# A change to a kernel

A Trainium2 kernel in raw Bass. Each change is traced through the code before it is run; then its result is given, and at the end why.

## The inputs

From the reference program:

~~~python
D_MODEL = 1024
BATCH = 1
SEQ = 512
DEPTH = 2
GRID_W = 64
CTX_LEN = 256
EPS = 1e-6
NEG = -1e30
Q_BLOCK = 128
ROPE_DIM = 64
ROPE_THETA = 10000.0
A_HEADS = 8
A_KV_HEADS = 2
A_HEAD_DIM = ROPE_DIM
A_WINDOW = 128
B_HEADS = 4
B_HEAD_DIM = ROPE_DIM
C_HEADS = 4
C_Q_RANK = 256
C_KV_RANK = 128
C_NOPE_DIM = 128
C_ROPE_DIM = ROPE_DIM
C_V_DIM = 128
D_HEADS = 8
D_HEAD_DIM = 64
D_WIN_ROWS = 8
D_WIN_COLS = 16
MIX_EVEN = A_HEADS * A_HEAD_DIM + B_HEADS * 2 * B_HEAD_DIM
MIX_ODD = C_HEADS * C_V_DIM + D_HEADS * D_HEAD_DIM
EVEN_SPLITS = (A_HEADS * A_HEAD_DIM, A_KV_HEADS * A_HEAD_DIM, A_KV_HEADS * A_HEAD_DIM, B_HEADS * 2 * B_HEAD_DIM, B_HEADS * 2 * B_HEAD_DIM, B_HEADS * 2 * B_HEAD_DIM, MIX_EVEN)
ODD_SPLITS = (C_Q_RANK, C_KV_RANK, C_ROPE_DIM, D_HEADS * D_HEAD_DIM, D_HEADS * D_HEAD_DIM, D_HEADS * D_HEAD_DIM, MIX_ODD)
IN_EVEN = sum(EVEN_SPLITS)
IN_ODD = sum(ODD_SPLITS)
HEAD_DIM = 64
LRU_WIDTH = 512
LRU_BLOCKS = 8
LRU_BLOCK = LRU_WIDTH // LRU_BLOCKS
def setup_inputs(seed=0):
    out = dict(first_inputs(seed))
    for name, value in second_inputs(seed + 1).items():
        if name != "x":
            out[name + "_2"] = value
    return out
def setup_inputs(seed=0):
    import zlib
    import numpy as np
    out = dict(_drawn_inputs(seed))
    spreads = {}
    factors = {'ev_norm_g': 6.452,
     'ev_b_ada': 2.707,
     'ev_a_sink': 8.0,
     'ev_b_lambda': 8.0,
     'ev_b_subln_g': 7.434,
     'od_norm_g': 8.0,
     'od_b_ada': 4.064,
     'od_c_q_norm_g': 8.0,
     'od_c_kv_norm_g': 8.0,
     'od_d_rpb': 8.0,
     'l0_norm_mix_2': 3.319,
     'l0_norm_ffn_2': 4.245,
     'l0_mod_b_2': 3.597,
     'l0_conv_b_2': 8.0,
     'l0_lru_ba_2': 8.0,
     'l0_lru_bx_2': 8.0,
     'l0_cmp_pe_k_2': 8.0,
     'l0_cmp_w1_k_2': 4.308,
     'l0_cmp_w2_k_2': 4.307,
     'l1_norm_mix_2': 5.349,
     'l1_norm_ffn_2': 4.345,
     'l1_mod_b_2': 5.687}
    for name, (base, spread) in spreads.items():
        noise = np.random.default_rng([zlib.crc32(name.encode()), seed]).standard_normal(out[name].shape)
        drawn = base * np.exp(spread * noise) if base else spread * noise
        out[name] = jnp.asarray(drawn.astype(out[name].dtype))
    for name, factor in factors.items():
        out[name] = (out[name] * factor).astype(out[name].dtype)
    return out
~~~

## The kernel

This version passes the check below. Parts that the changes do not touch are left out, as marked.

~~~python
from contextlib import ExitStack
import numpy as np
import concourse.bass as bass
from concourse import mybir
F32 = mybir.dt.float32
ALU = mybir.AluOpType
ACT = mybir.ActivationFunctionType
AXX = mybir.AxisListType.X
NEG = -1e30
LOW = -3e38
EPS = 1e-6
# ... lines 12 to 17 stand in the diff
    at = 0
    for name, n in (("c", 8), ("cc", 8), ("c2", 8), ("ev_g", 8), ("od_g", 8), ("l0m_g", 8), ("l0f_g", 8),
# ... lines 20 to 29 left out
class Queue:
    def __init__(self, sem, serial=False):
        self.sem = sem
# ... lines 33 to 37 left out
    def wait(self, after):
        for sem, value in after:
            if self.seen.get(sem.name, 0) < value:
                self.seen[sem.name] = value
                self.items.append((lambda e, s=sem, v=value: e.wait_ge(s, v)))
    def add(self, fn, after=(), sig=True):
        self.wait(after)
        if self.serial and self.n:
            self.wait([self.now()])
# ... lines 47 to 50 left out
        self.items.append(lambda e: fn(e).then_inc(self.sem, 1))
        return (self.sem, self.n)
    def now(self):
        return (self.sem, self.n)
# ... lines 55 to 57 left out
def mm(q, out, lhsT, rhs, start, stop, after=(), sig=False):
    q.mmn = q.mmn + 1
    return q.add(lambda e: e.matmul(out, lhsT, rhs, start=start, stop=stop, skip_group_check=True), after, sig)
def tr(q, out, in_, ident, after=(), sig=False):
    q.mmn = q.mmn + 1
    return q.add(lambda e: e.transpose(out, in_, ident), after, sig)
def tt(q, out, a, b, op, after=()):
    return q.add(lambda e: e.tensor_tensor(out, a, b, op), after)
# ... lines 66 to 69 left out
def stt(q, out, a, s, b, op0, op1, after=()):
    return q.add(lambda e: e.scalar_tensor_tensor(out=out, in0=a, scalar=s, in1=b, op0=op0, op1=op1), after)
def cp(q, out, a, after=()):
    return q.add(lambda e: e.tensor_copy(out, a), after)
# ... lines 74 to 77 left out
def ms(q, out, value, after=()):
    return q.add(lambda e: e.memset(out, value), after)
def rec(q, out, a, after=()):
    return q.add(lambda e: e.reciprocal(out, a), after)
def program(nc, A, out_d):
    ctx = ExitStack()
    with ctx:
        def sb(name, n):
            return ctx.enter_context(nc.sbuf_tensor(name, [128, n], F32))
        def sem(name):
            return ctx.enter_context(nc.semaphore(name))
        X = sb("X", 6144)
        H = sb("H", 6144)
        GB = sb("GB", 6144 + 9984)
        RING = sb("RING", NRING * 2048)
        ADA = sb("ADA", NADA * 1024)
        WK = sb("WK", 7680)
# ... lines 95 to 101 left out
        pe, av, dv = (Queue(sem(n)) for n in ("s_pe", "s_act", "s_dve"))
        po = Queue(sem("s_pool"), serial=True)
        sp = Queue(sem("s_sp"))
# ... lines 105 to 107 left out
        def dma(s, out, in_, after=(), q=sp):
            q.wait(after)
            q.items.append(lambda e: e.dma_start(out, in_).then_inc(s, 16))
            dma_count[s.name] = dma_count.get(s.name, 0) + 16
            return (s, dma_count[s.name])
# ... lines 113 to 128 left out
        def Xt(t, a=0, b=1024):
            return X[:, t * 1024 + a:t * 1024 + b]
        def Ht(k, a=0, b=768):
            return H[:, k * 768 + a:k * 768 + b]
        def Gt(k, a=0, b=768):
            return GB[:, k * 768 + a:k * 768 + b]
        def Bg(a, b):
            return GB[:, 6144 + a:6144 + b]
        def bank(i, a=0, b=512):
            return PS[:, i * 512 + a:i * 512 + b]
        bank_free = [[] for _ in range(8)]
        bank_at = [0]
        bank_set = [list(range(8))]
        def next_bank():
            bank_at[0] += 1
            return bank_set[0][bank_at[0] % len(bank_set[0])]
        s_c = sem("s_c")
        dma(s_c, VC[:, :], A["vec"])
        dma(s_c, CN[:, :], A["const"])
        sk = small(8)
        blam = WK[:, 7000:7256]
        def brow(ap, n):
# ... lines 151 to 181 stand in the diff
            ring_at[0] += 1
            s, n = i % NRING, plan[i][2]
            ap = RING[:, s * 2048:s * 2048 + n].rearrange("p (k n) -> p k n", k=k)
            return ap, ring_tok[i], i
        def ring_give(i, readers):
            ring_load(i + NRING, readers)
        cond = {}
        cond_t = {}
        for key in ("c", "cc", "c2"):
            th, s = small(8), small(8)
            a = act(av, th, vec(key, 0, 8), ACT.Tanh, scale=0.5, after=const_t)
            b = stt(dv, s, th, 1.0, vec(key, 0, 8), ALU.add, ALU.mult, after=[a])
            cond_t[key] = ts(dv, s, s, 0.5, None, ALU.mult, after=[b])
            cond[key] = s
        ada_sem = [sem(f"s_a{i}") for i in range(NADA)]
        s_bias = [sem("s_bias0"), sem("s_bias1")]
# ... lines 198 to 205 left out
        for st, (w, c0, cds, g) in stages.items():
            for grp in range(6):
                for j in range(2):
# ... lines 209 to 221 stand in the diff
            i = 0
            for st, (w, c0, cds, g) in stages.items():
                for grp in range(6):
# ... lines 225 to 228 left out
                    for n, cd in enumerate(cds):
                        a = ACC[:, n * 512:(n + 1) * 512]
                        t = ms(po, a, 0.0, after=acc_free[n])
                        chain.append(dma(s_bias[n], a[0:1, :], A[w + "_b"][:, c0 + grp * 512:c0 + (grp + 1) * 512],
                                         after=[t]))
# ... lines 234 to 246 stand in the diff
                    yield
                    for n, cd in enumerate(cds):
                        a = ACC[:, n * 512:(n + 1) * 512]
                        b = next_bank()
                        if kind < 2:
                            for f in range(4):
                                t = mm(pe, bank(b, f, f + 1), a[:, f * 128:(f + 1) * 128], ones[:, 0:1], True, True,
                                       after=[done] + bank_free[b] + const_t, sig=(f == 3))
                            if kind == 0:
                                e = cp(dv, shiftv[st, cd][:, half * 4:half * 4 + 4], bank(b, 0, 4), after=[t])
                            else:
                                e = stt(dv, scalev[st, cd][:, half * 4:half * 4 + 4], bank(b, 0, 4), 1.0,
# ... lines 259 to 279 left out
        def bg_step(n=1):
            for _ in range(n):
                next(bg, None)
# ... lines 283 to 324 left out
        LOC, ALLT = ((0, 512),), ((0, 512), (512, 256))
        def proj_fm(W, wt, mt, segs, evac, ks=8, src=Ht, src_t=None):
            src_t = h_t if src_t is None else src_t
            for s0, n in segs:
                b = next_bank()
                for k in range(ks):
                    p = mm(pe, bank(b, 0, n), W[:, k, mt * 128:(mt + 1) * 128], src(k, s0, s0 + n), k == 0,
                           k == ks - 1, after=[wt] + src_t[k] + (bank_free[b] if k == 0 else []), sig=(k == ks - 1))
                bank_free[b] = evac(bank(b, 0, n), s0, n, p)
            return pe.now()
        def proj_tm(W, wt, c0, ncol, tiles, evac, ks=8, src=Ht, src_t=None):
# ... lines 336 to 349 left out
        def fm_copy(dst, log, begin):
            def f(ps, s0, n, p):
                e = ev_copy(dst(s0, s0 + n), ps, [p] + begin)
                log.append(e)
                return [e]
            return f
# ... lines 356 to 363 left out
        def rope_fm(dst, log, begin):
            def f(ps, s0, n, p):
# ... lines 366 to 376 left out
                s = tt(dv, dst(0, 512), bank(b), sinT, ALU.mult, after=[m] + begin)
                e = tt(dv, dst(0, 512), dst(0, 512), rc, ALU.add, after=[s, d])
# ... lines 379 to 383 left out
        def silu_g(dst, log, begin):
            def f(ps, s0, n, p):
                d = dst(s0, s0 + n)
                a = act(av, d, ps, ACT.Tanh, scale=0.5, after=[p] + begin)
                e = stt(dv, d, d, 1.0, ps, ALU.add, ALU.mult, after=[a])
                log.append(e)
                return [e]
# ... lines 391 to 396 stand in the diff
        qz_t = ms(po, QZ[:, :], 0.0)
        qz_free = [[], [], []]
        def attention(units, begin):
# ... lines 400 to 402 left out
            for b in range(3):
                P_free[b] = list(begin)
            for b in range(2):
                PT_free[b] = list(begin)
# ... lines 407 to 411 left out
            def scores(u):
# ... lines 413 to 429 left out
                for h in range(nh):
# ... lines 431 to 436 left out
                    for i, (col, w, pairs) in enumerate(pieces):
                        for j, (l, r) in enumerate(pairs):
                            p = mm(pe, PS[:, sb_[h] * 512 + col:sb_[h] * 512 + col + w], z if l is None else l, r,
                                   j == 0, j == len(pairs) - 1, after=need,
                                   sig=(i == len(pieces) - 1 and j == len(pairs) - 1))
                    S = PS[:, sb_[h] * 512 + c0:sb_[h] * 512 + c0 + nk]
                    mask = U["masks"][h]
                    m, nm, su, e0 = sm[:, h:h + 1], sm[:, 2 + h:3 + h], sm[:, 4 + h:5 + h], sm[:, 6 + h:7 + h]
                    if mask is not None:
# ... lines 446 to 451 left out
                        src = Pb(u, h, 0, nk)
                        for b in banks:
                            bank_free[b] = [t]
                    else:
                        t = dv.add(lambda e, S=S, mk=m: e.tensor_reduce(mk, S, AXX, ALU.max), [p] + SM_free[u % 4])
                        src = S
# ... lines 458 to 470 left out
            def weigh(u):
# ... lines 472 to 476 left out
                if U.get("sink") is not None:
                    need = [tt(dv, su, su, e0, ALU.add, after=need)]
                t = rec(dv, r, su, after=need)
                if U.get("gate") is not None:
                    t = tt(dv, r, r, U["gate"], ALU.mult, after=[t] + U["gate_t"])
                if U.get("valid"):
                    t = ts(dv, r, r, CN[:, C_VALID:C_VALID + 1], None, ALU.mult, after=[t])
                if U.get("diff"):
                    t = ts(dv, r[:, 1:2], r[:, 1:2], lamn, None, ALU.mult, after=[t, lam_t])
                    a = ts(dv, Pb(u, 0, 0, nk), Pb(u, 0, 0, nk), r[:, 0:1], None, ALU.mult, after=[t])
                    tokP[u] = [stt(dv, Pb(u, 0, 0, nk), Pb(u, 1, 0, nk), r[:, 1:2], Pb(u, 0, 0, nk), ALU.mult,
                                   ALU.add, after=[a])]
                else:
                    tokP[u] = [ts(dv, Pb(u, h, 0, nk), Pb(u, h, 0, nk), r[:, h:h + 1], None, ALU.mult, after=[t])
# ... lines 491 to 496 stand in the diff
                groups = []
# ... lines 498 to 503 left out
                for gi, g in enumerate(groups):
                    bk = next_bank()
                    kw = blocks[g[0]][2]
                    for j, i in enumerate(g):
                        h, col, _, V, O = blocks[i]
                        p = tr(pe, bank(bk, j * 128, (j + 1) * 128)[0:kw, :], Pb(u, h, col, col + kw), ident,
                               after=tokP[u] + bank_free[bk], sig=(j == len(g) - 1))
                    dst, src = PTb(u, g[0], 0, len(g) * 128)[0:kw, :], bank(bk, 0, len(g) * 128)[0:kw, :]
# ... lines 512 to 518 left out
            def products(u):
# ... lines 520 to 529 left out
                for z, i in enumerate(order):
# ... lines 531 to 533 left out
                    p = mm(pe, O, V, PTb(u, i, 0, 128)[0:kw, :], st, U["last"] and i == by[h][-1],
                           after=need + [PTtok[u][i]], sig=(z == len(order) - 1))
                    if z % 4 == 3:
                        yield
                PT_free[u % 2] = [p]
                if U.get("done"):
# ... lines 540 to 548 stand in the diff
                b = products(i - 3) if 0 <= i - 3 < n else iter(())
                going = True
# ... lines 551 to 556 left out
            bank_set[0] = list(range(8))
        def out_proj(name, tiles, slots, st, y_t, begin, each=None):
            Ws = [ring_take(name, 8) for _ in range(4)]
# ... lines 560 to 587 left out
        def final_norm(gname, begin, store=None):
            s_f = sem("s_" + gname)
# ... lines 590 to 600 left out
        s_store = [sem(f"s_st{t}") for t in range(4)]
# ... lines 602 to 612 left out
        gsub = small(1)
        gsub_t = ts(dv, gsub, vec("subln"), (1.0 - LAM_INIT) * 0.5, None, ALU.mult)
# ... lines 615 to 617 left out
        def col_norm(srcs, n, div):
            b, nt = next_bank(), n // 128
            r, i = cn_r[cn_n[0] % 2][:, 0:nt], cn_n[0] % 2
            cn_n[0] += 1
            for t in range(nt):
                for k, (sq, tok) in enumerate(srcs):
                    p = mm(pe, bank(b, t, t + 1), sq[:, t * 128:(t + 1) * 128], ones[:, 0:1], k == 0,
                           k == len(srcs) - 1, after=[tok] + bank_free[b] + const_t,
                           sig=(t == nt - 1 and k == len(srcs) - 1))
            e = ts(dv, r, bank(b, 0, nt), 1.0 / div, EPS, ALU.mult, ALU.add, after=[p] + cn_free[i])
            bank_free[b] = [e]
            e = tt(po, r, r, mhalf[:, 0:nt], ALU.pow, after=[e, mhalf_t])
            sq = srcs[0][0]
# ... lines 631 to 639 stand in the diff
        begin = mark()
        for t in range(6):
# ... lines 642 to 645 left out
        begin = mark()
        qa, ka, va = (lambda t, a, b: Bg(t * 768 + a, t * 768 + b)), (lambda a, b: Bg(3072 + a, 3072 + b)), 3840
        log = []
        for j in range(2):
# ... lines 650 to 656 stand in the diff
        proj_tm(W, wt, 128, 128, range(6), tm_copy(lambda t: Bg(va + t * 128, va + (t + 1) * 128), log, begin))
        ring_give(ci, [pe.now()])
        glog = []
        for j in range(4):
# ... lines 661 to 667 stand in the diff
        def pairs_of(Q, K, c_pieces):
            return dict(q=[Q(0), Q(1)], halves=[0, 1],
# ... lines 670 to 672 left out
        ylog = [[] for _ in range(8)]
# ... lines 674 to 724 left out
        begin = mark()
# ... lines 726 to 728 left out
        log = []
        for which in (qb, kb):
            for j in range(2):
# ... lines 732 to 744 stand in the diff
        htmp_free = [[], []]
        h_n = [0]
        def diff_done(t, s0, n, ob):
            def f(p):
                i = h_n[0] % 2
                h_n[0] += 1
# ... lines 751 to 762 stand in the diff
        for t in range(4):
            for s0, nq, kl in ((0, 4, [(0, 0, 512), (512, 512, 256)]), (512, 2, [(0, 512, 256)])):
                ob = o_bank()
                nk = sum(w for _, _, w in kl)
                for n in range(nq):
# ... lines 768 to 770 left out
                    units.append(dict(
                        **pairs_of(lambda h, t=t, n=n, s0=s0: half(qb(t, s0 + n * 128, s0 + n * 128 + 128), h),
                                       lambda k0, w, t=t: kb(t, k0, k0 + w), kl),
                        nk=nk, masks=[None] * 2, scale=0.125, pv=pv, diff=True, first=True, last=True,
                        after=ready, obanks=[ob], done=diff_done(t, s0, nq * 128, ob) if n == nq - 1 else None))
# ... lines 776 to 779 left out
        begin = mark()
# ... lines 781 to 787 left out
        begin = mark()
        cq = lambda k, a, b: WK[:, 2048 + k * 512 + a:2048 + k * 512 + b]
        ckv = lambda k, a, b: WK[:, 3072 + a:3072 + b]
        sqw = lambda k, a, b: WK[:, 3840 + k * 768 + a:3840 + k * 768 + b]
# ... lines 792 to 796 left out
        log = []
        W, wt, ci = ring_take("od_in1", 8)
        for m in range(2):
# ... lines 800 to 806 stand in the diff
        W, wt, ci = ring_take("od_in1", 8)
        log = []
        proj_fm(W, wt, 0, ALLT, fm_copy(lambda a, b: ckv(0, a, b), log, begin))
        ckv_log = list(log)
        proj_fm(W, wt, 1, ALLT, rope_fm(kr, log, begin))
        ring_give(ci, [pe.now()])
# ... lines 813 to 819 stand in the diff
        W, wt, ci = ring_take("od_qb", 2)
        for m in range(4):
            proj_fm(W, wt, m, LOC, fm_copy(lambda a, b, m=m: qn(m, a, b), log, begin), 2, cq, cq_t)
        for m in range(2):
            proj_fm(W, wt, 4 + m, LOC, rope_fm(lambda a, b, m=m: qr(m, a, b), log, begin), 2, cq, cq_t)
        ring_give(ci, [pe.now()])
        W, wt, ci = ring_take("od_kvb", 1)
        for m in range(4):
            proj_fm(W, wt, m, ALLT, fm_copy(lambda a, b, m=m: kn(m, a, b), log, begin), 1, ckv, ckv_t)
        proj_tm(W, wt, 512, 512, range(6), tm_copy(lambda t: Bg(vm + t * 512, vm + (t + 1) * 512), log, begin), 1,
                ckv, ckv_t)
        ring_give(ci, [pe.now()])
        glog = []
        for j in range(4):
# ... lines 834 to 840 stand in the diff
        ylog = [[] for _ in range(8)]
        units = []
        for h in range(4):
            ob = o_bank()
            for n in range(4):
# ... lines 846 to 850 left out
                def done(p, h=h, ob=ob):
                    e = stt(dv, Gt(h, 0, 512), bank(ob), 0.5, Gt(h, 0, 512), ALU.mult, ALU.mult, after=[p] + ready)
                    ylog[h].append(e)
# ... lines 854 to 860 left out
        begin = mark()
        s_e = [sem(f"s_e{i}") for i in range(6)]
# ... lines 863 to 865 left out
        def load_bias(h, begin, r=None):
            r = WK[:, h * 1024:(h + 1) * 1024] if r is None else r
            t = ms(po, r, 0.0, after=begin)
            for z in range(2):
                src = bass.AP(tensor=A["rpb"].tensor, offset=h * 593 + 16, ap=[[1, 64], [31, 15], [1, 64]])
# ... lines 871 to 884 left out
        log = []
        for j in range(2):
# ... lines 887 to 905 stand in the diff
        zero256 = maskA[:, 128:384]
        for h in range(6):
# ... lines 908 to 910 left out
        raw_free = [list(ready)]
# ... lines 912 to 944 left out
        def ffn(st, gu, wd, slot, nxt, begin, follow):
# ... lines 946 to 952 left out
            for f in range(22):
# ... lines 954 to 960 left out
                proj_fm(W, wt, 0, LOC, keep(0))
                bg_g = bank_at[0] % 8
                proj_fm(W, wt, 1, LOC, keep(1))
                bg_u = bank_at[0] % 8
                ring_give(ci, [pe.now()])
# ... lines 966 to 969 left out
                b = stt(dv, tmp, tmp, 1.0, pg, ALU.add, ALU.mult, after=[a])
                c = stt(dv, at(f, 0, 512), tmp, 0.5, pu, ALU.mult, ALU.mult, after=[b, tu] + begin)
                bank_free[bg_g] = [b]
# ... lines 973 to 979 stand in the diff
            each = follow(begin)
            for hh in range(2):
                for cj in range(6):
                    nf = 4 if cj < 5 else 2
                    W, wt, ci = ring_take(wd, 4)
                    for z in range(nf):
                        f = cj * 4 + z
                        for t in range(4):
                            b = hh * 4 + t
                            p = mm(pe, bank(b), at(f, t * 128, t * 128 + 128), W[:, z, :], f == 0, f == 21,
                                   after=[wt, a_t[f]] + (bank_free[b] if f == 0 else []),
                                   sig=(t == 3 or f == 21))
# ... lines 992 to 1010 left out
        begin = mark()
        axp = lambda t, a, b: Bg(t * 516 + a, t * 516 + b)
        xc = lambda t: Bg(2064 + t * 512, 2064 + (t + 1) * 512)
        q0 = lambda t, a, b: Bg(4112 + t * 512 + a, 4112 + t * 512 + b)
# ... lines 1015 to 1017 left out
        hid2 = [Bg(8336 + i * 64, 8336 + i * 64 + 62) for i in range(2)]
        kct, vct, gts = Bg(8464, 8495), Bg(8496, 8624), 8624
# ... lines 1020 to 1022 left out
        def gelu_g(t):
            def f(ps, s0, n, p):
# ... lines 1025 to 1028 left out
                a = tt(dv, tmp, tmp, ps, ALU.mult, after=[a])
                a = act(av, tmp, tmp, ACT.Tanh, scale=GELU_C, after=[a])
                e = stt(dv, Gt(t, 0, 512), tmp, 1.0, ps, ALU.add, ALU.mult, after=[a] + begin)
# ... lines 1032 to 1034 left out
            return f
        for j in range(2):
# ... lines 1037 to 1043 stand in the diff
            W, wt, ci = ring_take("l0_in1", 8)
            for m in range(2):
# ... lines 1046 to 1048 left out
                proj_fm(W, wt, m, LOC, fm_copy(lambda a, b, t=t: axp(t, a + 3, b + 3), log, begin))
                e = ts(dv, xc(t), axp(t, 0, 512), vec("conv_w", t * 4), vec("conv_b", t), ALU.mult, ALU.add,
                       after=[z, log[0]] + begin)
                for k in range(1, 4):
# ... lines 1053 to 1059 stand in the diff
            W, wt, ci = ring_take("l0_in1", 8)
            for g in range(2):
                def ev2(ps, s0, n, p, i=i, g=g):
                    d = kc2[i][:, g * 512:(g + 1) * 512]
                    a = act(av, d[0:64, :], ps[0:64, :], ACT.Copy, after=[p] + begin)
                    b = cp(dv, d[64:128, 0:511], ps[64:128, 1:512], after=[p] + begin)
                    c2_t[i].extend([a, b])
# ... lines 1067 to 1073 stand in the diff
        t = act(av, l_e, l_e, ACT.Exp, scale=-1.0, after=[t])
        t = ts(dv, l_s, l_e, 2.0, None, ALU.add, after=[t])
        t = rec(dv, l_s, l_s, after=[t])
        t = tt(dv, l_s, l_s, l_e, ALU.mult, after=[t])
        t = tt(dv, l_q, l_s, l_s, ALU.mult, after=[t])
        t = ts(dv, l_p, l_q, 1.0 / 17, 1.0 / 15, ALU.mult, ALU.add, after=[t])
        for d in (13, 11, 9, 7, 5, 3, 1):
            t = tt(dv, l_p, l_p, l_q, ALU.mult, after=[t])
            t = ts(dv, l_p, l_p, 1.0 / d, None, ALU.add, after=[t])
        t = tt(dv, l_p, l_p, l_s, ALU.mult, after=[t])
        t2 = ts(dv, l_q, lam, -1.0, 0.0, ALU.mult, ALU.max, after=[t])
        t = stt(dv, l_q, l_p, 2.0, l_q, ALU.mult, ALU.add, after=[t2])
# ... lines 1086 to 1094 stand in the diff
            p1 = mm(pe, bank(b1), W[:, t, :], xc(t), True, True, after=[wt, xc_t[t]] + bank_free[b1], sig=True)
            p2 = mm(pe, bank(b2), W[:, 4 + t, :], xc(t), True, True, after=bank_free[b2], sig=True)
            a1 = act(av, u, bank(b1), ACT.Tanh, bias=hba[:, t:t + 1], scale=0.5, after=[p1] + hb_t + w_free[t % 2])
            a2 = act(av, w, bank(b2), ACT.Tanh, bias=hbx[:, t:t + 1], scale=0.5, after=[p2] + w_free[t % 2])
            bank_free[b1], bank_free[b2] = [a1], [a2]
            a1 = act(av, u, u, ACT.Tanh, bias=m2sp[:, t:t + 1], scale=m2sp[:, t:t + 1], after=[a1, m2_t])
            c = ts(dv, rr, u, -1.0, 1.0, ALU.mult, ALU.add, after=[a1] + w_free[t % 2])
            c = rec(dv, rr, rr, after=[c])
            s = ts(po, sq, u, -1.0, 0.0, ALU.mult, ALU.max, after=[a1] + w_free[t % 2])
            s = act(av, sq, sq, ACT.Sqrt, after=[s])
            w2 = stt(dv, w, w, 1.0, xc(t), ALU.add, ALU.mult, after=[a2])
            f0 = small(1)
            f1 = ts(dv, f0, w[:, 0:1], 0.5, None, ALU.mult, after=[w2])
            s = tt(dv, sq, sq, rr, ALU.mult, after=[s, c])
            s = tt(dv, w, w, sq, ALU.mult, after=[s, w2, f1])
            s = cp(dv, w[:, 0:1], f0, after=[s])
            a = stt(dv, u, u, 1.0, rr, ALU.add, ALU.mult, after=[c, a1])
            sc = dv.add(lambda e, rr=rr, u=u, w=w: e.tensor_tensor_scan(rr, u, w, 0.0, ALU.mult, ALU.add), [a, s])
# ... lines 1113 to 1119 stand in the diff
        W2, w2t, c2i = ring_take("l0_cw2", 1)
        W2 = W2[:, 0, :]
        MARKS.append(("23-"+'hz = []', [q.n for q in (pe, av, dv, po)]));
        hz = []
        for i in range(2):
            W, wt, ci = Ws[i]
            b1, b2 = next_bank(), next_bank()
            kv = kc2[i].rearrange("p (g t) -> p g t", g=2)
            for l in range(16):
                p = mm(pe, bank(b1, 0, 62), W[:, l, :], kv[:, :, 2 * l:2 * l + 481:16], l == 0, l == 15,
                       after=[wt] + c2_t[i] + bank_free[b1])
                p = mm(pe, bank(b2, 0, 1), W[:, l, :], W2[:, 128 + i * 16 + l:129 + i * 16 + l], l == 0, l == 15,
                       after=[w2t] + bank_free[b2], sig=(l == 15))
            ring_give(ci, [pe.now()])
            pb = small(1)
            a = cp(dv, pb, bank(b2, 0, 1), after=[p])
            z, g = hid[i], hid2[i]
            a = ts(dv, z, bank(b1, 0, 62), pb, None, ALU.add, after=[a] + begin)
            bank_free[b1], bank_free[b2] = [a], [a]
            a = tt(dv, g, z, z, ALU.mult, after=[a])
            a = ts(dv, g, g, 0.044715, 1.0, ALU.mult, ALU.add, after=[a])
            a = tt(dv, g, g, z, ALU.mult, after=[a])
# ... lines 1142 to 1168 stand in the diff
        def sig_gate(ps, t, p):
            d = Bg(gts + t * 24, gts + (t + 1) * 24)
# ... lines 1171 to 1174 left out
        ring_give(ci, [pe.now()])
# ... lines 1176 to 1219 left out
        begin = mark()
# ... lines 1221 to 1227 left out
        SC = lambda n: WK[:, off[n]:off[n] + (n + 1) * 128]
        WO = lambda n: WK[:, 1280 + off[n]:1280 + off[n] + (n + 1) * 128]
        log = []
        W, wt, ci = ring_take("l1_vw", 8)
# ... lines 1232 to 1237 left out
        ring_give(ci, [pe.now()])
        W, wt, ci = ring_take("l1_in", 8)
        proj_fm(W, wt, 0, LOC, fm_copy(kk, log, begin))
        proj_fm(W, wt, 1, LOC, fm_copy(ki, log, begin))
        ring_give(ci, [pe.now()])
        for j in range(2):
# ... lines 1244 to 1250 stand in the diff
        rl_free = [[] for _ in range(4)]
        sc_t = {}
        z = 0
        for n in range(1, 4):
            w = (n + 1) * 128
            prev = []
            for h in range(8):
                b = next_bank()
                zq = QZ[:, (z % 3) * 256 + (h % 2) * 128:(z % 3) * 256 + (h % 2) * 128 + 128]
                c = cp(po, half(zq, h % 2), half(qi(h // 2, n * 128, n * 128 + 128), h % 2),
                       after=idx_t + qz_free[z % 3])
                p = mm(pe, bank(b, 0, w), zq, ki(0, w), True, True, after=[c] + idx_t + bank_free[b], sig=True)
# ... lines 1263 to 1278 left out
        for r in range(16):
            for n in range(1, 4):
                src = SC(n) if r == 0 else WO(n)
                lt[n] = dv.add(lambda e, n=n, src=src: e.max(m8[n], src), [lt[n]])
            for n in range(1, 4):
                src = SC(n) if r == 0 else WO(n)
# ... lines 1285 to 1298 left out
        ylog = [[] for _ in range(8)]
# ... lines 1300 to 1342 left out
def _chunks(w, cols=256):
    k, n = w.shape
    return np.ascontiguousarray(w.reshape(k // 128, 128, n // cols, cols).transpose(2, 1, 0, 3)).reshape(
        n // cols, 128, -1)
# ... lines 1347 to 1388 left out
def _layout(i):
# ... lines 1390 to 1405 left out
    p4, p8 = _pairs(8, 4), _pairs(16, 8)
# ... lines 1407 to 1412 left out
    out["od_in2"] = _chunks(w[:, np.concatenate([np.arange(1984, 3008), np.arange(448, 1984)])])
    h = np.arange(4)[:, None] * 192
    out["od_qb"] = _chunks(i["od_c_w_qb"][0][:, np.concatenate([(h + np.arange(128)).ravel(),
                                                                (h + 128 + np.arange(64)).ravel()])], 768)
    h = np.arange(4)[:, None] * 256
    out["od_kvb"] = _chunks(i["od_c_w_kvb"][0][:, np.concatenate([(h + np.arange(128)).ravel(),
                                                                  (h + 128 + np.arange(128)).ravel()])], 1024)
    out["od_out"] = _chunks(i["od_w_out"][0])
# ... lines 1421 to 1423 left out
    w = i["l0_w_in_2"]
    a = np.arange(64)
# ... lines 1426 to 1432 stand in the diff
    for z, name in enumerate(("l0_lru_wa_2", "l0_lru_wx_2")):
# ... lines 1434 to 1436 left out
    out["l0_lru"] = bd.reshape(1, 128, 1024)
    out["l0_cw1"] = np.stack([i[n].reshape(16, 128, 128).transpose(1, 0, 2).reshape(128, 2048)
                              for n in ("l0_cmp_w1_k_2", "l0_cmp_w1_v_2")])
    out["l0_cw2"] = np.concatenate([i["l0_cmp_w2_k_2"], i["l0_cmp_w2_v_2"], i["l0_cmp_pe_k_2"].reshape(16, 128).T,
                                    i["l0_cmp_pe_v_2"].reshape(16, 128).T], axis=1)[None]
    out["l0_out"] = _chunks(i["l0_w_out_2"][np.concatenate([np.arange(512), 512 + p4])])
    w = i["l1_w_in_2"]
    out["l1_vw"] = _chunks(w[:, np.concatenate([np.arange(1152, 1280), np.arange(1856, 1864)])], 136)
    out["l1_in"] = _chunks(w[:, np.concatenate([np.arange(1024, 1152), 1792 + a, 1792 + a, np.arange(1280, 1792),
# ... lines 1446 to 1466 left out
~~~

## The check

Each version is built for the chip and then run in the instruction-level simulator with its race detector on. The run must end, and the outputs must be finite and agree with the reference within bounds. A version can fail by a data race, a semaphore race, a deadlock, NaN or inf, wrong values, a read of memory that it has not written, or a refusal by the build. The simulator fills memory that was never written with NaN and refuses most reads of bytes that still belong to an earlier tile.

## Change 1, to the kernel above

~~~diff
--- before.py
+++ after.py
@@ -12,6 +12,7 @@
 LAM_INIT = 0.2
 NRING = 4
 NADA = 2
+NEARLY = 15
 GELU_C = 0.7978845608028654
 VEC = {}
 def _vec_layout():
@@ -151,31 +152,24 @@
             return bass.AP(tensor=ap.tensor, offset=0, ap=[[0, 128], [1, n]])
         dma(s_c, sk, brow(A["sink"], 8))
         const_t = [dma(s_c, blam, brow(A["blam"], 256))]
-        s_x = sem("s_x")
-        x_t = []
-        for t in range(6):
-            src = A["x"][t * 128:(t + 1) * 128, :] if t < 4 else A["ctx"][(t - 4) * 128:(t - 3) * 128, :]
-            x_t.append(dma(s_x, Xt(t), src))
-        x_loaded = [x_t[-1]]
         plan = []
         for name, nch, n in (("ev_in", 13, 2048), ("ev_out", 4, 2048), ("od_in1", 2, 2048), ("od_qb", 1, 1536),
                              ("od_kvb", 1, 1024), ("od_in2", 10, 2048), ("od_out", 4, 2048), ("l0_in1", 6, 2048),
-                             ("l0_lru", 1, 1024), ("l0_cw1", 2, 2048), ("l0_cw2", 1, 160), ("l0_in2", 4, 2048),
+                             ("l0_cw1", 2, 2048), ("l0_cw2", 1, 160), ("l0_in2", 1, 2048), ("l0_lru", 1, 1024),
+                             ("l0_in3", 3, 2048),
                              ("l0_gts", 1, 192), ("l0_out", 4, 2048), ("l0_gu", 22, 2048), ("l0_wd", 12, 2048),
                              ("l1_vw", 1, 1088), ("l1_in", 7, 2048), ("l1_out", 4, 2048), ("l1_gu", 22, 2048),
                              ("l1_wd", 12, 2048)):
             for j in range(nch):
                 plan.append((name, j, n))
         ring_sem = [sem(f"s_r{i}") for i in range(NRING)]
-        ring_tok = []
+        ring_tok = {}
         ring_at = [0]
         def ring_load(i, after):
             if i < len(plan):
                 name, j, n = plan[i]
                 s = i % NRING
-                ring_tok.append(dma(ring_sem[s], RING[:, s * 2048:s * 2048 + n], A[name][j], after))
-        for i in range(NRING):
-            ring_load(i, [])
+                ring_tok[i] = dma(ring_sem[s], RING[:, s * 2048:s * 2048 + n], A[name][j], after)
         def ring_take(name, k):
             i = ring_at[0]
             assert plan[i][0] == name, (plan[i], name)
@@ -209,13 +203,23 @@
                     for kh in range(2):
                         ada_plan.append((w, (c0 // 256 + grp * 2 + j) * 2 + kh))
         ada_tok = []
+        early_sem = [sem(f"s_ea{i}") for i in range(NEARLY)]
+        def ada_place(i):
+            if i < NEARLY:
+                return GB[:, i * 1024:(i + 1) * 1024]
+            return ADA[:, (i % NADA) * 1024:(i % NADA + 1) * 1024]
         def ada_load(i, after):
             if i < len(ada_plan):
                 w, j = ada_plan[i]
-                s = i % NADA
-                ada_tok.append(dma(ada_sem[s], ADA[:, s * 1024:(s + 1) * 1024], A[w][j], after))
-        for i in range(NADA):
+                ada_tok.append(dma(early_sem[i] if i < NEARLY else ada_sem[i % NADA], ada_place(i), A[w][j], after))
+        for i in range(NEARLY + NADA):
             ada_load(i, [])
+        s_x = sem("s_x")
+        for t in range(6):
+            src = A["x"][t * 128:(t + 1) * 128, :] if t < 4 else A["ctx"][(t - 4) * 128:(t - 3) * 128, :]
+            x_loaded = [dma(s_x, Xt(t), src)]
+        for i in range(NRING):
+            ring_load(i, [])
         acc_free = [[], []]
         gate_free = [[], []]
         def ada_steps():
@@ -234,13 +238,14 @@
                     for j in range(2):
                         last = list(chain)
                         for kh in range(2):
-                            wv = ADA[:, (i % NADA) * 1024:(i % NADA + 1) * 1024].rearrange("p (k n) -> p k n", k=4)
+                            wv = ada_place(i).rearrange("p (k n) -> p k n", k=4)
                             for k in range(4):
                                 for n, cd in enumerate(cds):
                                     a = ACC[:, n * 512 + j * 256:n * 512 + (j + 1) * 256]
                                     last[n] = stt(dv, a, wv[:, k, :], cond[cd][:, kh * 4 + k:kh * 4 + k + 1], a,
                                                   ALU.mult, ALU.add, after=[ada_tok[i], last[n], cond_t[cd]])
-                            ada_load(i + NADA, [dv.now()])
+                            if i >= NEARLY:
+                                ada_load(i + NADA, [dv.now()])
                             i += 1
                             yield
                     done = dv.now()
@@ -391,6 +396,7 @@
             return f
         P_free = [[], [], []]
         PT_free = [[], []]
+        later = []
         SMs = [small(12) for _ in range(4)]
         SM_free = [[] for _ in range(4)]
         lamn = small(1)
@@ -491,6 +497,7 @@
                                for h in range(nh)]
                 SM_free[u % 4] = [tokP[u][-1]]
             PTtok = {}
+            assert not later
             def turned(u):
                 U = units[u]
                 blocks = U["pv"]
@@ -540,9 +547,12 @@
                     fr = U["done"](p)
                     for b in ob:
                         bank_free[b] = fr
-            for i in range(n + 3):
+            for i in range(n + 6):
                 if i < n:
                     scores(i)
+                for g in later[:]:
+                    if next(g, "end") == "end":
+                        later.remove(g)
                 if 0 <= i - 1 < n:
                     weigh(i - 1)
                 a = turned(i - 2) if 0 <= i - 2 < n else iter(())
@@ -631,9 +641,10 @@
             for t in range(nt):
                 d = ts(dv, sq[:, t * 128:(t + 1) * 128], ident, r[:, t:t + 1], None, ALU.mult, after=[e, p])
             cn_free[i] = [d]
+            yield None
             b = next_bank()
             p = mm(pe, bank(b, 0, n), ones, sq, True, True, after=[d] + bank_free[b], sig=True)
-            return b, p
+            yield b, p
         allowed["ev"] = True
         bg_until(lambda: vec_done.get("ev"))
         MARKS.append(("0-"+'begin = mark', [q.n for q in (pe, av, dv, po)]));
@@ -650,7 +661,7 @@
             W, wt, ci = ring_take("ev_in", 8)
             for m in range(2):
                 proj_fm(W, wt, m, ALLT, rope_fm(lambda a, b, t=2 * j + m: qa(t, a, b), log, begin))
-                bg_step()
+                bg_step(3)
             ring_give(ci, [pe.now()])
         W, wt, ci = ring_take("ev_in", 8)
         proj_fm(W, wt, 0, ALLT, rope_fm(ka, log, begin))
@@ -661,7 +672,7 @@
             W, wt, ci = ring_take("ev_in", 8)
             for m in range(2):
                 proj_fm(W, wt, m, ALLT, silu_g(lambda a, b, t=2 * j + m: Gt(t, a, b), glog, begin))
-                bg_step()
+                bg_step(3)
             ring_give(ci, [pe.now()])
         MARKS.append(("3-"+'ready = mark', [q.n for q in (pe, av, dv, po)]));
         ready = mark()
@@ -732,13 +743,13 @@
                 W, wt, ci = ring_take("ev_in", 8)
                 for m in range(2):
                     proj_fm(W, wt, m, ALLT, rope_fm(lambda a, b, t=2 * j + m, w=which: w(t, a, b), log, begin))
-                    bg_step()
+                    bg_step(3)
                 ring_give(ci, [pe.now()])
         for j in range(2):
             W, wt, ci = ring_take("ev_in", 8)
             proj_tm(W, wt, 0, 256, range(6),
                     tm_copy(lambda t, j=j: Bg(vb + t * 512 + j * 256, vb + t * 512 + j * 256 + 256), log, begin))
-            bg_step()
+            bg_step(3)
             ring_give(ci, [pe.now()])
         MARKS.append(("6-"+'ready = mark', [q.n for q in (pe, av, dv, po)]));
         ready = mark()
@@ -751,12 +762,18 @@
                 o, sq = H[:, i * 1024:i * 1024 + n], H[:, i * 1024 + 512:i * 1024 + 512 + n]
                 a = act(av, o, bank(ob, 0, n), ACT.Copy, after=[p] + htmp_free[i] + ready)
                 b = act(av, sq, o, ACT.Square, after=[a] + htmp_free[i])
-                rb, r = col_norm([(sq, b)], n, 128)
-                c = stt(dv, o, o, gsub, bank(rb, 0, n), ALU.mult, ALU.mult, after=[r, gsub_t])
-                bank_free[rb] = [c]
-                e = tt(dv, Gt(4 + t, s0, s0 + n), Gt(4 + t, s0, s0 + n), o, ALU.mult, after=[c])
-                htmp_free[i] = [e]
-                ylog[4 + t].append(e)
+                def rest():
+                    steps = col_norm([(sq, b)], n, 128)
+                    yield
+                    next(steps)
+                    yield
+                    rb, r = next(steps)
+                    c = stt(dv, o, o, gsub, bank(rb, 0, n), ALU.mult, ALU.mult, after=[r, gsub_t])
+                    bank_free[rb] = [c]
+                    e = tt(dv, Gt(4 + t, s0, s0 + n), Gt(4 + t, s0, s0 + n), o, ALU.mult, after=[c])
+                    htmp_free[i] = [e]
+                    ylog[4 + t].append(e)
+                later.append(rest())
                 return [a]
             return f
         units = []
@@ -800,7 +817,7 @@
             proj_fm(W, wt, m, LOC, fm_copy(lambda a, b, m=m: cq(m, a, b), log, begin))
         ring_give(ci, [pe.now()])
         sqs = [(sqw(k, 0, 512), act(av, sqw(k, 0, 512), cq(k, 0, 512), ACT.Square, after=[log[k]])) for k in range(2)]
-        rb, r = col_norm(sqs, 512, 256)
+        rb, r = list(col_norm(sqs, 512, 256))[1]
         cq_t = [[stt(dv, cq(k, 0, 512), cq(k, 0, 512), vec("cq_g", k), bank(rb), ALU.mult, ALU.mult, after=[r])]
                 for k in range(2)]
         bank_free[rb] = list(cq_t[1])
@@ -813,7 +830,7 @@
         ckv_t = [[]]
         for z, (a0, a1) in enumerate(((0, 512), (512, 768))):
             s = act(av, sqw(0, a0, a1), ckv(0, a0, a1), ACT.Square, after=[ckv_log[z], cq_t[0][0], cq_t[1][0]])
-            rb, r = col_norm([(sqw(0, a0, a1), s)], a1 - a0, 128)
+            rb, r = list(col_norm([(sqw(0, a0, a1), s)], a1 - a0, 128))[1]
             ckv_t[0].append(stt(dv, ckv(0, a0, a1), ckv(0, a0, a1), vec("ckv_g"), bank(rb, 0, a1 - a0), ALU.mult,
                                 ALU.mult, after=[r]))
             bank_free[rb] = [ckv_t[0][-1]]
@@ -834,7 +851,7 @@
             W, wt, ci = ring_take("od_in2", 8)
             for m in range(2):
                 proj_fm(W, wt, m, LOC, silu_g(lambda a, b, t=2 * j + m: Gt(t, a, b), glog, begin))
-                bg_step()
+                bg_step(3)
             ring_give(ci, [pe.now()])
         MARKS.append(("12-"+'ready = mark', [q.n for q in (pe, av, dv, po)]));
         ready = mark()
@@ -887,19 +904,19 @@
             W, wt, ci = ring_take("od_in2", 8)
             for m in range(2):
                 proj_fm(W, wt, m, LOC, fm_copy(lambda a, b, t=2 * j + m: qd(t, a, b), log, begin))
-                bg_step()
+                bg_step(3)
             ring_give(ci, [pe.now()])
         for j in range(2):
             W, wt, ci = ring_take("od_in2", 8)
             for m in range(2):
                 proj_fm(W, wt, m, ALLT, fm_copy(lambda a, b, t=2 * j + m: kd(t, a, b), log, begin))
-                bg_step()
+                bg_step(3)
             ring_give(ci, [pe.now()])
         for j in range(2):
             W, wt, ci = ring_take("od_in2", 8)
             proj_tm(W, wt, 0, 256, range(6),
                     tm_copy(lambda t, j=j: Bg(vd + t * 512 + j * 256, vd + t * 512 + j * 256 + 256), log, begin))
-            bg_step()
+            bg_step(3)
             ring_give(ci, [pe.now()])
         MARKS.append(("15-"+'ready = mark', [q.n for q in (pe, av, dv, po)]));
         ready = mark()
@@ -973,7 +990,7 @@
                 bank_free[bg_u] = [c]
                 tmp_free[i] = [c]
                 a_t.append(c)
-                bg_step(2)
+                bg_step(3)
             bg_until(lambda: done_stage.get(st))
             MARKS.append(("20-"+'begin = mark', [q.n for q in (pe, av, dv, po)]));
             begin = mark()
@@ -1037,7 +1054,7 @@
             W, wt, ci = ring_take("l0_in1", 8)
             for m in range(2):
                 proj_fm(W, wt, m, LOC, gelu_g(2 * j + m))
-                bg_step(2)
+                bg_step(3)
             ring_give(ci, [pe.now()])
         xc_t = []
         for j in range(2):
@@ -1053,7 +1070,7 @@
                     e = stt(dv, xc(t), axp(t, k, k + 512), vec("conv_w", t * 4 + k), xc(t), ALU.mult, ALU.add,
                             after=[e])
                 xc_t.append(e)
-                bg_step(2)
+                bg_step(3)
             ring_give(ci, [pe.now()])
         c2_t = [[], []]
         for i in range(2):
@@ -1067,7 +1084,7 @@
                     return [a, b]
                 proj_fm(W, wt, g, LOC, ev2)
             ring_give(ci, [pe.now()])
-            bg_step(2)
+            bg_step(3)
         l_e, l_s, l_q, l_p, m2sp, hba, hbx = (small(4) for _ in range(7))
         lam = vec("lam", 0, 4)
         t = act(av, l_e, lam, ACT.Abs)
@@ -1086,9 +1103,8 @@
         m2_t = ts(dv, m2sp, l_q, -2.0, None, ALU.mult, after=[t])
         hb_t = [ts(dv, hba, vec("ba", 0, 4), 0.5, None, ALU.mult), ts(dv, hbx, vec("bx", 0, 4), 0.5, None, ALU.mult)]
         ylog = [[] for _ in range(8)]
-        W, wt, ci = ring_take("l0_lru", 8)
         w_free = [[ag_t[-1]], [ag_t[-1]]]
-        for t in range(4):
+        def lru_tile(t, W, wt):
             wb = (t % 2) * 2560
             u, w, rr, sq = (WK[:, wb + z * 512:wb + (z + 1) * 512] for z in range(4))
             b1, b2 = next_bank(), next_bank()
@@ -1113,7 +1129,6 @@
             e = stt(dv, Gt(t, 0, 512), rr, 0.5, Gt(t, 0, 512), ALU.mult, ALU.mult, after=[sc])
             w_free[t % 2] = [e]
             ylog[t].append(e)
-        ring_give(ci, [pe.now()])
         Ws = []
         for i in range(2):
             Ws.append(ring_take("l0_cw1", 16))
@@ -1142,27 +1157,38 @@
             a = act(av, g, g, ACT.Tanh, scale=GELU_C, after=[a])
             a = stt(dv, g, g, 1.0, z, ALU.add, ALU.mult, after=[a])
             hz.append(ts(dv, g, g, 0.5, None, ALU.mult, after=[a]))
-        b1, b2 = next_bank(), next_bank()
-        for g in range(2):
-            p = mm(pe, bank(b1, 0, 31)[64 * g:64 * g + 64, :], W2[:, 0:64], hid2[0][:, g * 31:g * 31 + 31], True, True,
-                   after=hz + bank_free[b1])
-            p = mm(pe, bank(b2, g * 64, g * 64 + 64)[0:31, :], hid2[1][:, g * 31:g * 31 + 31], W2[:, 64:128], True,
-                   True, after=bank_free[b2], sig=(g == 1))
-        ring_give(c2i, [pe.now()])
-        bank_free[b1] = [cp(dv, kct, bank(b1, 0, 31), after=[p] + begin)]
-        bank_free[b2] = [cp(dv, vct[0:31, :], bank(b2, 0, 128)[0:31, :], after=[p] + begin)]
+        def compressed():
+            b1, b2 = next_bank(), next_bank()
+            for g in range(2):
+                p = mm(pe, bank(b1, 0, 31)[64 * g:64 * g + 64, :], W2[:, 0:64], hid2[0][:, g * 31:g * 31 + 31], True, True,
+                       after=hz + bank_free[b1])
+                p = mm(pe, bank(b2, g * 64, g * 64 + 64)[0:31, :], hid2[1][:, g * 31:g * 31 + 31], W2[:, 64:128], True,
+                       True, after=bank_free[b2], sig=(g == 1))
+            ring_give(c2i, [pe.now()])
+            bank_free[b1] = [cp(dv, kct, bank(b1, 0, 31), after=[p] + begin)]
+            bank_free[b2] = [cp(dv, vct[0:31, :], bank(b2, 0, 128)[0:31, :], after=[p] + begin)]
         log = []
-        for j in range(2):
-            W, wt, ci = ring_take("l0_in2", 8)
-            for m in range(2):
-                proj_fm(W, wt, m, LOC, fm_copy(lambda a, b, t=2 * j + m: q0(t, a, b), log, begin))
-                bg_step(2)
-            ring_give(ci, [pe.now()])
         W, wt, ci = ring_take("l0_in2", 8)
         for m in range(2):
+            proj_fm(W, wt, m, LOC, fm_copy(lambda a, b, t=m: q0(t, a, b), log, begin))
+            bg_step(3)
+        ring_give(ci, [pe.now()])
+        WL, wlt, cl = ring_take("l0_lru", 8)
+        lru_tile(0, WL, wlt)
+        W, wt, ci = ring_take("l0_in3", 8)
+        for m in range(2):
+            proj_fm(W, wt, m, LOC, fm_copy(lambda a, b, t=2 + m: q0(t, a, b), log, begin))
+            lru_tile(1 + m, WL, wlt)
+        ring_give(ci, [pe.now()])
+        compressed()
+        W, wt, ci = ring_take("l0_in3", 8)
+        for m in range(2):
             proj_fm(W, wt, m, LOC, fm_copy(lambda a, b, m=m: ks(m, a, b), log, begin))
+            if m == 0:
+                lru_tile(3, WL, wlt)
         ring_give(ci, [pe.now()])
-        W, wt, ci = ring_take("l0_in2", 8)
+        ring_give(cl, [pe.now()])
+        W, wt, ci = ring_take("l0_in3", 8)
         proj_tm(W, wt, 0, 256, range(4), tm_copy(lambda t: Bg(v0 + t * 256, v0 + (t + 1) * 256), log, begin))
         ring_give(ci, [pe.now()])
         W, wt, ci = ring_take("l0_gts", 8)
@@ -1244,7 +1270,7 @@
             W, wt, ci = ring_take("l1_in", 8)
             for m in range(2):
                 proj_fm(W, wt, m, LOC, fm_copy(lambda a, b, t=2 * j + m: qi(t, a, b), log, begin))
-                bg_step()
+                bg_step(3)
             ring_give(ci, [pe.now()])
         MARKS.append(("29-"+'idx_t = mark', [q.n for q in (pe, av, dv, po)]));
         idx_t = mark()
@@ -1426,7 +1452,8 @@
     out["l0_in1"] = _chunks(w[:, np.concatenate([np.arange(0, 1024), 1536 + a, 1536 + a, 1600 + a, 1600 + a,
                                                  1664 + a, 1664 + a, 1728 + a, 1728 + a])])
     b = np.arange(128)
-    out["l0_in2"] = _chunks(w[:, np.concatenate([1024 + p4, 1792 + b, 2048 + b, 1920 + b, 2176 + b])])
+    in2 = _chunks(w[:, np.concatenate([1024 + p4, 1792 + b, 2048 + b, 1920 + b, 2176 + b])])
+    out["l0_in2"], out["l0_in3"] = in2[:1], in2[1:]
     gt = np.array([2304 + hd * 3 + br for br in range(3) for t in range(4) for hd in (t, t + 4)])
     out["l0_gts"] = _chunks(w[:, gt], 24)
     bd = np.zeros((128, 8, 128), np.float32)
~~~

### Trace

1. The hunks in order.
- `NEARLY = 15`: a constant.
- x loads move below the ada loads, `x_t` goes, and `x_loaded` keeps the last token.
- Plan: l0_lru moves behind cw1, cw2 and one l0_in2 chunk; l0_in3 takes three chunks. `ring_tok` becomes a dict.
- Ada: chunks 0..14 land in GB on 15 new semaphores; refills start at i=15.
- `later`, `assert not later`, `range(n + 6)`: deferred work in attention.
- `col_norm` becomes a generator; its three printed callers are adapted.
- `bg_step` counts rise to 3 in many places.
- `lru_tile` and `compressed` become functions called between projections; the host layout splits l0_in2.

2. Do the early chunks fit? Chunk 14 is `GB[:, 14336:15360]`, and GB has 6144+9984 = 16128 columns. They overlap Gt (0..6143) and Bg up to Bg-column 9215, so the question is who writes GB first. A stage has 6 groups × 2 j × 2 kh = 24 chunks. Groups 0..3 are shift and scale (`kind < 2`), which is 16 chunks, 0..15. `bg_until(lambda: vec_done.get("ev"))` comes before the first `begin = mark()`, and the scale vector's second half needs chunks 12..15. All DVE reads of chunks 0..14 therefore precede that mark. The printed Bg and Gt writers (`rope_fm`, `tm_copy`, `silu_g`) take `+ begin` from a later mark. The line that sets `vec_done`, the order of `stages` and the body of `mark` are left out; their printed uses agree with this reading.

3. Ada refills. The initial loop loads 0..16. Chunk 15 goes to `15 % 2` = slot 1 and chunk 16 to slot 0, each on its own `ada_sem`. At i=0..14 nothing is loaded. At i=15, `ada_load(17, [dv.now()])` writes slot 1, the one just read, after DVE's count. At i=16, chunk 18 goes to slot 0. `ada_tok` is appended in the order 0..16, 17, 18, so `ada_tok[i]` matches. Each early semaphore gets one DMA and is waited at 16; each slot semaphore has one DMA in flight. The Trainium skill's DMA page asks for one semaphore per in-flight slot, because only the full count shows that a transfer landed; that holds here.

4. x. Six DMAs share `s_x`, and the surviving token has value 96, the total, so no partial count can satisfy it. Could a printed line still name `x_t`? None does; hidden readers are not visible. The loads wait on nothing, so moving them on SP makes no cycle.

5. Ring indices: ev_in 0–12, ev_out 13–16, od_in1 17–18, od_qb 19, od_kvb 20, od_in2 21–30, od_out 31–34, l0_in1 35–40, cw1 41–42, cw2 43, in2 44, lru 45, in3 46–48, gts 49, l0_out 50–53. Walking it:
- gives 35..40 load 39..44;
- takes 41, 42, 43; giving 41 loads 45, giving 42 loads 46;
- take 44, give 44 loads 48 in slot 0; take 45 and hold it in slot 1;
- take 46, give 46 loads 50 in slot 2;
- `compressed()` gives 43, which loads 47 in slot 3;
- take 47 after that, give it (loads 51), give 45 (loads 49);
- take 48, give it (loads 52); take 49, give it (loads 53);
- out_proj takes 50..53, all loaded.
The issue order 48, 50, 47, 51, 49 would misplace a list append, but the dict stores by index. Per slot the order is 44,48,52; 45,49,53; 46,50; 47,51, so semaphore values rise in use order. Each take finds its key.

6. Deadlock through SP? Chunk 47 is issued behind 48 and 50, which wait for the PE's work on 44 and 46. The PE reaches `compressed` without needing 47 or anything queued later. Every wait names a token created earlier in the trace, so generation order is a valid schedule.

7. Do the gives cover the readers? For 45, `ring_give(cl, [pe.now()])` follows `lru_tile(3)` and the signalled end of the ks projection. For 43, it follows the `sig=(g == 1)` matmul, and the W2 columns read in the hz loop precede that. Both hold.

8. Host split: `_chunks` gives q0 tiles 0,1; q0 tiles 2,3; ks; v. `in2[:1]` and `in2[1:]` give 1 and 3 chunks, and the code uses t=m, then t=2+m, then ks, then v. The plan's 1 and 3 agree.

9. Does the later LRU meet other data? It reads xc (Bg 2064..4111) and writes WK 0..2047 and 2560..4607, plus Gt. q0 begins at 4112. The addresses of ks, v0, kc2 and hid are on hidden lines; Bg 6160..8207 holds exactly 1024 for ks plus 1024 for v0 below hid2 at 8336 with 128 columns left for hid. kc2 was already live across the whole LRU in the old order, so it cannot share its WK bytes. `w_free` is a list changed by index inside the function; tiles 0 and 2 share a half and tile 2 waits on tile 0's `e`. Python locals `u, w, rr, sq` stay inside. Both banks are released before the next `next_bank()`. `compressed` reads the same `begin`, since no mark intervenes.

10. `rest()`. It needs three `next` calls. There are 24 units with `done` at 3, 5, 9, 11, ..., 23. Unit 3's products run at iteration 6; calls come at 7, 8, 9. Unit 5's come at 9, 10, 11. Is `htmp_free[0]` stale when unit 9 reuses buffer 0? Unit 9 is done at iteration 12, after the finish at 9, so the new ACT copy waits for the DVE's `e`. A middle case, unit 15: done at 18, buffer 0 freed at 15. The last, unit 23: done at 26, calls at 27, 28, 29, and `range(30)` ends at 29. The list is empty for the following mark and assertion, and ylog is complete before out_proj.

11. Inside `col_norm`: `bank_free[b]` and `cn_free[i]` are set before `yield None`; the second half's bank gets `bank_free[rb] = [c]` in the same step as its matmul. A plain `yield` returns None, not "end"; the loop runs over a copied list. The closure's `i, o, sq, b` belong to one call of `f`. `list(...)[1]` is the pair `(b, p)`. The output bank is still released by `[a]`, its only reader.

12. `bg_step(3)`: more background between projections. The steps stand after bank lists are updated; in ffn, `bank_free[bg_u] = [c]` precedes the step, and `bg_g`, `bg_u` are taken before it. Running ahead could overwrite a live gate; `gate_free` and `allowed` exist for that, but their use is on lines left out.

13. Weighing. No printed line yields a fault. The riskiest access is the early weight DMA into GB, closed by `bg_until(lambda: vec_done.get("ev"))` followed by `begin = mark()`; next is the H scratch reuse, closed by the three-iteration finish against a six-unit reuse distance. The residual doubt is the gate run-ahead on hidden lines. The forecast is a pass.

Verdict before the run: it passes the check (chance of passing: 87 in 100).

### Result

The version passed the check.

## Why change 1 passed

A near version failed with a data race:

~~~text
RaceCondition: Single-core race (core 0)
WRITE(RING) without proper synchronization with prior op READ(RING) which is PE instruction #3124, but this WRITE is only synchronized with PE instructions through #3123. The current op is SDMA packets on HWDGE queue of SP (qSPDynamicHW) engines 0,1,2,3,4,5,6,7,8,9,10,11,12,13,14,15 (#218 on engine 0).
Prior Instruction I-4650 :  PE Matmult wait:S[s_act]>=537 out=[dt.float32@PS_set:[[4096, 128], [1, 512]]] in=[dt.float32@H_set:[[6144, 128], [1, 512]], dt.float32@RING_set+6144:[[8192, 128], [1, 128]]] start_tensor_calc=True stop_tensor_calc=False tile_size=(128, 128) tile_position=(0, 0) 
[cut]
~~~

From that version to this one:

~~~diff
--- before.py
+++ after.py
@@ -164,5 +164,5 @@
                 plan.append((name, j, n))
         ring_sem = [sem(f"s_r{i}") for i in range(NRING)]
-        ring_tok = []
+        ring_tok = {}
         ring_at = [0]
         def ring_load(i, after):
@@ -170,5 +170,5 @@
                 name, j, n = plan[i]
                 s = i % NRING
-                ring_tok.append(dma(ring_sem[s], RING[:, s * 2048:s * 2048 + n], A[name][j], after))
+                ring_tok[i] = dma(ring_sem[s], RING[:, s * 2048:s * 2048 + n], A[name][j], after)
         def ring_take(name, k):
             i = ring_at[0]
~~~

The riskiest place is the ring's load order. Each give loads the chunk `NRING` ahead in its own slot, and the gives now leave index order: giving 44, 46, 43, 47, 45 issues loads 48, 50, 47, 51, 49. `ring_take` returns `ring_tok[i]`, so the token must be stored under the chunk's index. `ring_tok[i] = dma(...)` does that.

The near version has `ring_tok.append(...)`. There position 47 holds chunk 48's token, a slot 0 semaphore, so the ks projection that takes chunk 47 never waits for its own load.

The message fits: the read is at `RING_set+6144`, which is 3 × 2048, slot 3, with `H_set` as moving operand and `start_tensor_calc=True`. The unordered WRITE is likely chunk 47's load. `ring_give(c2i, [pe.now()])` orders it only behind the products in `compressed()`, through #3123. The next PE instruction, #3124, is likely the first ks matmul.

The rule comes from the code and the message: a reader must be ordered behind the DMA that fills its slot, here by a wait for that DMA's semaphore. The DMA page agrees that the full completion count marks landed data.

The trace in hindsight. The forecast was right. Step 5 decided it: it walked the gives, found the issue order 48, 50, 47, 51, 49, and said a list append would be misplaced while the dict stores by index. The near version's race confirms exactly that. Steps 2, 9 and 12 rested partly on left-out lines: the order of `stages`, the setting of `vec_done`, the addresses of ks, v0 and kc2, and the gate's run-ahead. The pass settles these doubts for the simulator's run and check; no chip run is shown.

To carry over. When a change lets ring slots be given back out of index order, list the loads in issue order and check that each take waits on its own chunk's token; a list filled by append is right only while loads are issued in index order.
